# Feed-forward pipeline: down-projection part B reordered, part A additions interleaved with the gate convolution, first tile's value split in halves, block rounding moved

A Trainium2 kernel in raw Bass, reviewed for correctness before it was run.

## The reference

~~~python
import math
import jax, jax.numpy as jnp
from jax import lax
import numpy as np
D_MODEL = 1024
BATCH = 1
SEQ = 1024
DEPTH = 2
HEAD_DIM = 64
A_HEADS = D_MODEL // 4 // HEAD_DIM
A_WIDTH = A_HEADS * HEAD_DIM
B_HEADS = D_MODEL // 2 // (2 * HEAD_DIM)
B_QK = B_HEADS * 2 * HEAD_DIM
B_V = B_HEADS * 2 * HEAD_DIM
C_WIDTH = D_MODEL // 4
MIX_WIDTH = A_WIDTH + B_V + C_WIDTH
IN_COLS = 3 * A_WIDTH + 2 * B_QK + B_V + 3 * C_WIDTH
SPLITS = (A_WIDTH, 2 * A_WIDTH, 3 * A_WIDTH,
          3 * A_WIDTH + B_QK, 3 * A_WIDTH + 2 * B_QK, 3 * A_WIDTH + 2 * B_QK + B_V,
          3 * A_WIDTH + 2 * B_QK + B_V + C_WIDTH, 3 * A_WIDTH + 2 * B_QK + B_V + 2 * C_WIDTH)
DILATED_PATTERNS = ((128, 1), (512, 4), (2048, 16))
Q_BLOCK = 128
CONV_WIDTH = 3
D_FF = ((8 * D_MODEL // 3 + 127) // 128) * 128
ROPE_THETA = 500000.0
ROPE_FRACTION = 4
NORM_EPS = 1e-6
SUBLN_EPS = 1e-5
kernel_name = "hybrid_dilated_diffattn_shortconv_block"
def rms_norm(x, g, eps=NORM_EPS):
    xf = x.astype(jnp.float32)
    y = xf * lax.rsqrt(jnp.mean(xf * xf, axis=-1, keepdims=True) + eps)
    return (y * g.astype(jnp.float32)).astype(x.dtype)
def partial_rope(x, pos):
    e = x.shape[-1]
    r = e // ROPE_FRACTION
    half = r // 2
    inv = ROPE_THETA ** (-(jnp.arange(half, dtype=jnp.float32) * 2.0 / r))
    ang = pos.astype(jnp.float32)[..., None] * inv
    cos = jnp.cos(ang)[:, :, None, :]
    sin = jnp.sin(ang)[:, :, None, :]
    xr = x[..., :r].astype(jnp.float32)
    x1, x2 = xr[..., :half], xr[..., half:]
    rot = jnp.concatenate([x1 * cos - x2 * sin, x1 * sin + x2 * cos], axis=-1).astype(x.dtype)
    return jnp.concatenate([rot, x[..., r:]], axis=-1)
def causal_dwconv(x, w):
    c = x.shape[-1]
    return lax.conv_general_dilated(
        x, w.astype(x.dtype)[:, None, :], window_strides=(1,),
        padding=[(CONV_WIDTH - 1, 0)], dimension_numbers=('NWC', 'WIO', 'NWC'),
        feature_group_count=c)
def dilated_window_branch(q, k, v, window, dilation):
    b, s, h, e = q.shape
    steps = window // dilation
    L = s // dilation
    nblk = -(-L // steps)
    Lp = nblk * steps
    def to_blocks(t):
        t = t.reshape(b, L, dilation, h, t.shape[-1]).transpose(0, 2, 3, 1, 4)
        t = jnp.pad(t, ((0, 0), (0, 0), (0, 0), (0, Lp - L), (0, 0)))
        return t.reshape(b, dilation, h, nblk, steps, t.shape[-1])
    def with_prev(t):
        prev = jnp.pad(t, ((0, 0), (0, 0), (0, 0), (1, 0), (0, 0), (0, 0)))[:, :, :, :-1]
        return jnp.concatenate([prev, t], axis=4)
    qb = to_blocks(q)
    kc = with_prev(to_blocks(k))
    vc = with_prev(to_blocks(v))
    sc = jnp.einsum('brhnqe,brhnke->brhnqk', qb, kc, preferred_element_type=jnp.float32)
    qi = jnp.arange(steps)[:, None]
    kj = jnp.arange(2 * steps)[None, :]
    dist = qi + steps - kj
    key_idx = jnp.arange(nblk)[:, None, None] * steps + kj - steps
    valid = (dist >= 0) & (dist <= steps) & (key_idx >= 0)
    sc = jnp.where(valid, sc, -jnp.inf)
    m = jnp.max(sc, axis=-1, keepdims=True)
    p = jnp.exp(sc - m)
    l = jnp.sum(p, axis=-1, keepdims=True)
    o = jnp.einsum('brhnqk,brhnke->brhnqe', p, vc) / l
    def from_blocks(t):
        f = t.shape[-1]
        t = t.reshape(b, dilation, h, Lp, f)[:, :, :, :L]
        return t.transpose(0, 3, 1, 2, 4).reshape(b, s, h, f)
    return from_blocks(o), from_blocks(m), from_blocks(l)
def dilated_mixture_attention(q, k, v):
    outs = [dilated_window_branch(q, k, v, w, d) for (w, d) in DILATED_PATTERNS]
    m_all = outs[0][1]
    for _, m_i, _ in outs[1:]:
        m_all = jnp.maximum(m_all, m_i)
    num = 0.0
    den = 0.0
    for o_i, m_i, l_i in outs:
        w_i = l_i * jnp.exp(m_i - m_all)
        num = num + w_i * o_i
        den = den + w_i
    return num / den
def differential_attention(q1, q2, k1, k2, v, lam):
    b, s, h, e = q1.shape
    nqb = s // Q_BLOCK
    kpos = jnp.arange(s)
    def blocks(t):
        return t.reshape(b, nqb, Q_BLOCK, h, t.shape[-1]).transpose(1, 0, 2, 3, 4)
    def one_block(args):
        q1b, q2b, i = args
        qpos = i * Q_BLOCK + jnp.arange(Q_BLOCK)
        causal = kpos[None, :] <= qpos[:, None]
        def attn(qb, kk):
            sc = jnp.einsum('bqhe,bkhe->bhqk', qb, kk, preferred_element_type=jnp.float32)
            return jax.nn.softmax(jnp.where(causal, sc, -jnp.inf), axis=-1)
        a = attn(q1b, k1) - lam * attn(q2b, k2)
        return jnp.einsum('bhqk,bkhe->bqhe', a, v)
    o = lax.map(one_block, (blocks(q1), blocks(q2), jnp.arange(nqb)))
    return o.transpose(1, 0, 2, 3, 4).reshape(b, s, h, v.shape[-1])
def hybrid_mixer(h, pos, w_in, lq1, lk1, lq2, lk2, subln_g, conv_w, w_out, layer_idx):
    b, s, _ = h.shape
    proj = h @ w_in
    aq, ak, av, bq, bk, bv, cb, cc, ch = jnp.split(proj, SPLITS, axis=-1)
    scale = HEAD_DIM ** -0.5
    aq = partial_rope(aq.reshape(b, s, A_HEADS, HEAD_DIM), pos) * scale
    ak = partial_rope(ak.reshape(b, s, A_HEADS, HEAD_DIM), pos)
    av = av.reshape(b, s, A_HEADS, HEAD_DIM)
    o_a = dilated_mixture_attention(aq, ak, av).astype(h.dtype).reshape(b, s, A_WIDTH)
    bq = bq.reshape(b, s, B_HEADS, 2, HEAD_DIM)
    bk = bk.reshape(b, s, B_HEADS, 2, HEAD_DIM)
    q1 = partial_rope(bq[:, :, :, 0], pos) * scale
    q2 = partial_rope(bq[:, :, :, 1], pos) * scale
    k1 = partial_rope(bk[:, :, :, 0], pos)
    k2 = partial_rope(bk[:, :, :, 1], pos)
    bv = bv.reshape(b, s, B_HEADS, 2 * HEAD_DIM)
    lam_init = 0.8 - 0.6 * math.exp(-0.3 * layer_idx)
    lam = (jnp.exp(jnp.sum(lq1.astype(jnp.float32) * lk1.astype(jnp.float32)))
           - jnp.exp(jnp.sum(lq2.astype(jnp.float32) * lk2.astype(jnp.float32))) + lam_init)
    o_b = differential_attention(q1, q2, k1, k2, bv, lam)
    o_b = rms_norm(o_b, subln_g, SUBLN_EPS) * (1.0 - lam_init)
    o_b = o_b.astype(h.dtype).reshape(b, s, B_V)
    o_c = cb * causal_dwconv(cc * ch, conv_w)
    return jnp.concatenate([o_a, o_b, o_c], axis=-1) @ w_out
def conv_glu_ffn(h, w_up, conv_w, w_down):
    gu = h @ w_up
    g, u = jnp.split(gu, 2, axis=-1)
    g = causal_dwconv(g, conv_w)
    return (jax.nn.silu(g) * u) @ w_down
def setup_inputs(seed: int = 0) -> dict:
    key = jax.random.key(seed)
    ks = jax.random.split(key, 16)
    def nrm(k, shape, scale):
        return jax.random.normal(k, shape, jnp.float32) * scale
    return {
        "x": nrm(ks[0], (BATCH, SEQ, D_MODEL), 1.0),
        "positions": jnp.tile(jnp.arange(SEQ, dtype=jnp.int32)[None, :], (BATCH, 1)),
        "norm_mix_g": 1.0 + nrm(ks[1], (DEPTH, D_MODEL), 0.05),
        "w_in": nrm(ks[2], (DEPTH, D_MODEL, IN_COLS), D_MODEL ** -0.5),
        "lambda_q1": nrm(ks[3], (DEPTH, HEAD_DIM), 0.1),
        "lambda_k1": nrm(ks[4], (DEPTH, HEAD_DIM), 0.1),
        "lambda_q2": nrm(ks[5], (DEPTH, HEAD_DIM), 0.1),
        "lambda_k2": nrm(ks[6], (DEPTH, HEAD_DIM), 0.1),
        "subln_g": 1.0 + nrm(ks[7], (DEPTH, 2 * HEAD_DIM), 0.05),
        "conv_mix_w": nrm(ks[8], (DEPTH, CONV_WIDTH, C_WIDTH), CONV_WIDTH ** -0.5),
        "w_out": nrm(ks[9], (DEPTH, MIX_WIDTH, D_MODEL), MIX_WIDTH ** -0.5),
        "norm_ffn_g": 1.0 + nrm(ks[10], (DEPTH, D_MODEL), 0.05),
        "w_up": nrm(ks[11], (DEPTH, D_MODEL, 2 * D_FF), D_MODEL ** -0.5),
        "conv_ffn_w": nrm(ks[12], (DEPTH, CONV_WIDTH, D_FF), CONV_WIDTH ** -0.5),
        "w_down": nrm(ks[13], (DEPTH, D_FF, D_MODEL), D_FF ** -0.5),
        "final_g": 1.0 + nrm(ks[14], (D_MODEL,), 0.05),
    }
def reference(x, positions, norm_mix_g, w_in, lambda_q1, lambda_k1, lambda_q2, lambda_k2,
              subln_g, conv_mix_w, w_out, norm_ffn_g, w_up, conv_ffn_w, w_down, final_g):
    h = x
    for layer in range(DEPTH):
        hn = rms_norm(h, norm_mix_g[layer])
        h = h + hybrid_mixer(hn, positions, w_in[layer], lambda_q1[layer], lambda_k1[layer],
                             lambda_q2[layer], lambda_k2[layer], subln_g[layer],
                             conv_mix_w[layer], w_out[layer], layer)
        hn = rms_norm(h, norm_ffn_g[layer])
        h = h + conv_glu_ffn(hn, w_up[layer], conv_ffn_w[layer], w_down[layer])
    return rms_norm(h, final_g)
_drawn_inputs = setup_inputs
def setup_inputs(seed=0):
    import zlib
    import numpy as np
    out = dict(_drawn_inputs(seed))
    spreads = {}
    factors = {}
    for name, (base, spread) in spreads.items():
        noise = np.random.default_rng([zlib.crc32(name.encode()), seed]).standard_normal(out[name].shape)
        drawn = base * np.exp(spread * noise) if base else spread * noise
        out[name] = __import__('jax').numpy.asarray(drawn.astype(out[name].dtype))
    for name, factor in factors.items():
        out[name] = (out[name] * factor).astype(out[name].dtype)
    return out
~~~

## The kernel before

This version passed the check below.

Parts that the change does not touch are left out, as marked.

~~~python
import math
from contextlib import ExitStack
import numpy as np
import concourse.bass as bass
import concourse.mybir as mybir
P = 128
D_MODEL = 1024
SEQ = 1024
DEPTH = 2
HEAD_DIM = 64
A_UNITS = D_MODEL // 4 // P
B_UNITS = D_MODEL // 2 // P
C_UNITS = D_MODEL // 4 // P
D_FF = ((8 * D_MODEL // 3 + 127) // 128) * 128
F_TILES = D_FF // P
KT = D_MODEL // P
QB = SEQ // P
HALF = 512
TAPS = 3
PAD = 16
DILATED = ((128, 1), (512, 4), (2048, 16))
ROPE_DIMS = HEAD_DIM // 4
ROPE_THETA = 500000.0
CHUNKS = P // ROPE_DIMS
CHUNK = SEQ // CHUNKS
NORM_EPS, SUBLN_EPS = 1e-6, 1e-5
SCALE = HEAD_DIM ** -0.5
NEG = -1e30
MIX_UNITS = A_UNITS + B_UNITS + C_UNITS
ATTENDING = A_UNITS + B_UNITS
LAYER_TILES = 4 * MIX_UNITS + 3 * F_TILES
TILES = DEPTH * LAYER_TILES
W_SLOTS = 2
PAIRS = F_TILES // 2
ROWS = KT // 2
PART_A_DOWNS, PART_B_DOWNS = 2 * ROWS, 5 * ROWS
PART_A_ADDS, PART_B_ADDS = 3 * ROWS, 5 * ROWS
PAIR_DOWNS, PAIR_ADDS = PART_A_DOWNS + PART_B_DOWNS, PART_A_ADDS + PART_B_ADDS
DOWNS = (PAIRS - 1) * PAIR_DOWNS + 2 * KT
ADDS = (PAIRS - 1) * PAIR_ADDS + 2 * KT
SUMMED_FFN, SUMMED = 5, 7
ROWS_BY_POOL = ((5, 6, 7), (2, 5))
PLAIN = (("A11", "B11", 0), ("A21", "B11", 1), ("A22", "B21", 1), ("A12", "B21", 0),
         ("A12", "B22", 2), ("A22", "B22", 1), ("A11", "B12", 2), ("A21", "B12", 1))
PLAIN_BLOCKS = ("A11", "A21", "A22", "A12")
STEADY = (("A11", "B11", 0), ("A22", "T4", 1), ("S1", "T1", 2), ("S2", "T2", 3), ("S3", "T3", 0), ("A12", "B21", 3),
          ("S4", "B22", 2))
SECOND = (("A11", "B11", 0), ("A12", "B21", 1), ("S4", "B22", 2), ("S3", "T3", 3), ("S2", "T2", 0), ("S1", "T1", 1),
          ("A22", "T4", 2))
PRODUCTS = len(STEADY)
SUMS = ("S1", "S3", "S2", "S4")
FIRST_SUMMED, GROUP = 2, 4
PAIR_GROUP = 5
SUM_GROUPS = (("up", 0), ("down", 0), ("up", 1), ("up", 2), ("down", 1), ("up", 3), ("up", 4))
SUM_JOBS = tuple((name, j) for first in range(0, len(SUM_GROUPS), 2) for name in SUMS
                 for j in range(first, min(first + 2, len(SUM_GROUPS))))
SUM_STEPS = 22
SUMMED_FIRST = 2 * PRODUCTS
PART_A = (("A11", "B11"), ("S1", "T1"))
PART_B = (("S2", "T2"), ("A12", "B21"), ("S3", "T3"), ("S4", "B22"), ("A22", "T4"))
MADE = [(x, k) for x in ("B11", "B21", "B22", "B12", "T3", "T2", "T4") for k in range(D_MODEL // 2 // P)]
ROUNDED = [(x, k) for x in ("B11", "B21", "B22", "B12") for k in range(D_MODEL // 2 // P)]
ROUNDED += [(x, k) for k in range(D_MODEL // 2 // P) for x in ("T3", "T1")]
ROUNDED += [(x, k) for x in ("T2", "T4") for k in range(D_MODEL // 2 // P)]
RESTED = [(x, k) for x in ("B11", "B21", "B22", "B12", "T3", "T2", "T4") for k in range(D_MODEL // 2 // P)]
LAYER_PRODUCTS = PRODUCTS * F_TILES
HALF_TILE = D_MODEL // 2
W_BLOCKS = 2 * W_SLOTS
TURNED_BLOCK = SUMMED_FIRST + len(PART_A) + PRODUCTS + len(PART_B) + 2
ROUNDED_BY_POOL = PRODUCTS + 3
F_SLOTS = 4
SLOT_ORDER = (2, 3, 1, 0)
RING_SLOTS = (2, 3, 1)
RING_PLACES = 2 * len(RING_SLOTS)
V_CONV_MIX = 0
V_CONV_FFN = V_CONV_MIX + TAPS * C_UNITS
V_NEG_LAM = V_CONV_FFN + TAPS * F_TILES
V_SUBLN_SCALED = V_NEG_LAM + 1
LAY = V_SUBLN_SCALED + 1
V_FFN_G, V_NEXT_G = LAY, LAY + KT
V_SUBLN = V_NEXT_G + KT
V_LAMBDA = V_SUBLN + 1
V_LAM_INIT = V_LAMBDA + 4
V_ONE_LESS = V_LAM_INIT + 1
NV = V_ONE_LESS + 1
TWO_PI = 2 * math.pi
TURN_A = 6.28125
TURN_B = float(np.float32(int((TWO_PI - TURN_A) * 2 ** 20) / 2 ** 20))
TURN_C = TWO_PI - TURN_A - TURN_B
ROUNDER = 1.5 * 2 ** 23
SIN_END = 3.1415925
C0, C1 = ATTENDING, ATTENDING + 1
Q, K, V = 0, 1, 2
GATED_B, GATED_C, GATED_H = 0, 1, 2
BEFORE = ((0, Q), (0, K), (0, V), (1, Q))
DURING = (((1, K), (1, V), (C0, GATED_C), (C0, GATED_H)),
# ... lines 97 to 100 left out
PROJECTIONS = BEFORE + tuple(t for unit in DURING for t in unit)
PROJECTED = 2 * len(PROJECTIONS)
PROJECTED_V = tuple(2 * (PROJECTIONS.index((u, V)) + 1) for u in range(ATTENDING))
FINAL = ATTENDING - 1
EARLY, OPENED = (0, 1, 2), (3, 4)
LATE = (5, 6, 7)
LATE_ORDER = ((5, 0), (6, 0), (7, 0), (7, 1), (6, 1), (5, 1))
NARROW = "narrow"
OUT_TILES = EARLY + OPENED + (NARROW,) + LATE + (LATE[0],)
OUT_ORDER = OPENED + EARLY + LATE
OUT_EARLY = 2 * len(EARLY)
OUT_HALVES = OUT_EARLY + 2 * KT
LAYER_HALVES = PROJECTED + OUT_HALVES
ATTENTION_TILES = len(PROJECTIONS) + len(OUT_TILES)
SPLIT_BY_POOL = (0, 1, 2, 3, C0)
PENULTIMATE = FINAL - 1
MIX_ORDER = SPLIT_BY_POOL + (C1, PENULTIMATE)
# ... lines 118 to 188 left out
def build(nc, x_t, positions, stream, vectors, first_g, rope, identity, causal, dilation, out_t):
    f32, f32r, bf16, i32 = (mybir.dt.float32, mybir.dt.float32r, mybir.dt.bfloat16, mybir.dt.int32)
    ALU, ACT = mybir.AluOpType, mybir.ActivationFunctionType
    saved_h = nc.dram_tensor("saved_h", (D_MODEL, SEQ), f32, kind="Internal").ap()
    saved_tables = nc.dram_tensor("saved_tables", (2, P, SEQ), f32, kind="Internal").ap()
    summed = nc.dram_tensor("summed", (DEPTH, len(SUMS), F_TILES, P, HALF), f32, kind="Internal").ap()
    summed_downs = nc.dram_tensor("summed_downs", (DEPTH, len(SUMS), PAIRS, P, HALF), f32, kind="Internal").ap()
# ... lines 196 to 198 left out
    with ctx:
        def sbuf(name, shape, dtype=f32):
            return ctx.enter_context(nc.sbuf_tensor(name, shape, dtype))
        def sem(name):
            return ctx.enter_context(nc.semaphore(name))
        def shared(*tensors):
            with ExitStack() as scope:
                return [scope.enter_context(nc.sbuf_tensor(*tensor)) for tensor in tensors]
# ... lines 207 to 241 left out
        ps = ctx.enter_context(nc.psum_tensor("ps", [P, 8, HALF], f32))
# ... lines 243 to 274 left out
        PROJ, SCORE, TURNED, HEAD = 0, 2, 6, 7
        CHAINED, SINGLE = (4, 5, 6, 7), (0, 1, 3, 2)
        UP_ADDED = (5, 6, 6, 7)
        SPARE = SCORE + 2
        IDLE = (SCORE + 1, SCORE + 3)
        ROW_BANKS, RING = (4, 5, 6, 7, 0, 1, 3, 2), (4, 5, 0, 1)
        UNREAD, LAST_AGAIN = 6, 7
        NORM, THIRD, LAST_SQUARES = (SCORE, SCORE + 1), (TURNED, HEAD), (TURNED, HEAD)
        CHAIN = (4, 5, 6, 7)
        ADDED_UP = {0: 3, 1: 4, 3: 6, 2: 7}
        OPEN_BANKS = {OPENED[0]: (PROJ, PROJ + 1), OPENED[1]: (SCORE, SCORE + 2)}
# ... lines 286 to 291 left out
        def heads_of(u):
            return final_heads if u == FINAL else heads
        def gain_of(layer, column, m):
            return vec[:, layer, column + m:column + m + 1]
        stage_full = [sem(f"stage_full{s}") for s in range(F_SLOTS)]
# ... lines 297 to 335 left out
        roots_ready = sem("roots_ready")
        heads_ready, heads_turned, mix_kept = sem("heads_ready"), sem("heads_turned"), sem("mix_kept")
        conv_done = sem("conv_done")
        mix_by_pool, mix_hi_done, mix_lo_done = sem("mix_by_pool"), sem("mix_hi_done"), sem("mix_lo_done")
        final_hi, final_lo = sem("final_hi"), sem("final_lo")
        penultimate_hi, penultimate_lo = sem("penultimate_hi"), sem("penultimate_lo")
        last_silu, last_value, last_hi, last_lo = sem("last_silu"), sem("last_value"), sem("last_hi"), sem("last_lo")
        value_ready, hi_ready, mix_ready = sem("value_ready"), sem("hi_ready"), sem("mix_ready")
        gate_ready, gate_used = sem("gate_ready"), sem("gate_used")
        conv_ready, silu_done = sem("conv_ready"), sem("silu_done")
        out_ready, out_done = sem("out_ready"), sem("out_done")
        scaled_ready, out_by_pool = sem("scaled_ready"), sem("out_by_pool")
        block = ctx.enter_context(nc.Block())
# ... lines 349 to 396 left out
        def wait_used(engine, layer, n):
# ... lines 398 to 400 left out
            else:
                engine.wait_ge(down_done, layer * DOWNS + count)
        def step_of(layer, u, i):
            return (layer * ATTENDING + u) * QB + i
# ... lines 405 to 540 left out
        def _(pool):
# ... lines 542 to 721 left out
            for layer in range(DEPTH):
# ... lines 723 to 738 left out
                for what, n in feed_forward():
                    pair = (n - 1) // 2
                    if what == "down":
                        later_weights(4)
                    elif what == "part_a":
                        if n == 0:
                            later_weights(1)
                            form_t1(layer, 0)
                            later_weights(1)
                            rest_t1(layer, 0)
                        else:
                            later_weights(2)
                    elif what == "part_b":
                        rest_t2(layer, n)
                        rest_t4(layer, n)
                        later_weights(4)
                    elif n == 0:
# ... lines 756 to 775 left out
        def _(pe):
# ... lines 777 to 785 left out
            def ready(n):
                pe.wait_ge(w_ready, n + 1)
                return slot_of(n)
            def next_block():
                n = block_at[0]
                block_at[0] += 1
# ... lines 792 to 840 left out
            def product(x, b, fresh=None):
                n = next_block()
                pe.wait_ge(block_ready, n + 1)
                rows_of_product(n, x, b, fresh).then_inc(product_done, 1)
            def first_products(layer):
# ... lines 846 to 848 left out
                for i, (a, x, b) in enumerate(PLAIN):
                    pe.wait_ge(block_ready, blocks[a] + 1)
                    if i < 2:
                        take_bank(b)
# ... lines 853 to 871 left out
            def products(layer, f):
                before, pair = PRODUCTS * (layer * F_TILES + f), (f - 2) // 2
                added = layer * ADDS + pair * PAIR_ADDS
                for _, x, b in STEADY:
                    if x == "T3":
                        pe.wait_ge(first_kept, layer * F_TILES + f + 1)
                    elif x == "B21":
                        pe.wait_ge(combined, before + 1)
                    elif x == "B22":
                        pe.wait_ge(combined, before + 5)
                    elif f % 2 == 0:
                        pe.wait_ge(add_done, added + 1 + 2 * (SINGLE.index(b) + 1))
                    else:
                        pe.wait_ge(add_done, added + PART_A_ADDS + 3 * ROWS + SINGLE.index(b) + 1)
                    product(x, b)
            def down_row(n, x, m, b, start):
                columns = slice(m * P, (m + 1) * P)
                hi, lo = mixed_halves[x]
                pe.matmul(bank(b), block_of(w_hi, n)[:, columns], hi, start=start, stop=False, skip_group_check=True)
                pe.matmul(bank(b), block_of(w_hi, n)[:, columns], lo, start=False, stop=False, skip_group_check=True)
                pe.matmul(bank(b), block_of(w_lo, n)[:, columns], hi, start=False, stop=True, skip_group_check=True)\
                  .then_inc(down_done, 1)
            def part_a(layer, pair):
                added, done = layer * ADDS + pair * PAIR_ADDS, layer * (PAIRS - 1) + pair
                a11, s1 = next_block(), next_block()
                pe.wait_ge(block_ready, a11 + 1)
                pe.wait_ge(b1_rested, done + 1)
                for m, b in enumerate(CHAINED):
                    if pair:
                        pe.wait_ge(add_done, added - ROWS + m + 1)
                    down_row(a11, "B11", m, b, True)
                pe.wait_ge(block_ready, s1 + 1)
                pe.wait_ge(t_rested, 4 * done + 1)
                for m, b in enumerate(SINGLE):
                    pe.wait_ge(combined, PRODUCTS * (layer * F_TILES + 2 * pair + 1) + UP_ADDED[m])
                    down_row(s1, "T1", m, b, True)
            def part_b(layer, pair):
                added, done = layer * ADDS + pair * PAIR_ADDS, layer * (PAIRS - 1) + pair
                here = added + PART_A_ADDS
                s2, a12, s3, s4, a22 = (next_block() for _ in range(5))
                pe.wait_ge(block_ready, s2 + 1)
                pe.wait_ge(t_rested, 4 * done + 3)
                for m, b in enumerate(CHAINED):
                    pe.wait_ge(add_done, added + (1 + 2 * ROWS + m if m else 1))
                    down_row(s2, "T2", m, b, False)
                pe.wait_ge(block_ready, a12 + 1)
                pe.wait_ge(b2_rested, done + 1)
                for m, b in enumerate(SINGLE):
                    pe.wait_ge(combined, PRODUCTS * (layer * F_TILES + 2 * pair + 2) + UP_ADDED[m])
                    down_row(a12, "B21", m, b, True)
                pe.wait_ge(block_ready, s3 + 1)
                for m, b in enumerate(CHAINED):
                    pe.wait_ge(add_done, here + m + 1)
                    down_row(s3, "T3", m, b, False)
                pe.wait_ge(block_ready, s4 + 1)
                for m, b in enumerate(SINGLE):
                    pe.wait_ge(add_done, here + ROWS + m + 1)
                    down_row(s4, "B22", m, b, True)
                pe.wait_ge(block_ready, a22 + 1)
                pe.wait_ge(t_rested, 4 * done + 4)
                for m, b in enumerate(CHAINED):
                    pe.wait_ge(add_done, here + 2 * ROWS + m + 1)
                    down_row(a22, "T4", m, b, False)
            def last_down(layer):
# ... lines 936 to 939 left out
                pe.wait_ge(mix_ready, layer + 1)
                pe.wait_ge(add_done, half_added(layer, 0, 0) - 1)
                for f in range(2):
                    if f:
                        pe.wait_ge(last_lo, 2 * layer + 1)
                    for m, b in enumerate(ROW_BANKS):
                        if m % (KT // 2) == 0:
                            pe.wait_ge(block_ready, blocks[m // (KT // 2) * 2 + f] + 1)
                        if f == 0 and b in ADDED_UP:
                            pe.wait_ge(combined, PRODUCTS * ((layer + 1) * F_TILES - 1) + ADDED_UP[b])
                        ended = part(f, m, 0, b)
                        if f:
                            ended.then_inc(down_done, 1)
                last = layer == DEPTH - 1
                pe.wait_ge(last_lo, 2 * (layer + 1))
                for m in range(KT):
# ... lines 956 to 963 left out
                    if last and m >= len(RING):
                        pe.wait_ge(add_done, half_added(layer, m - len(RING), 1))
                    else:
                        pe.wait_ge(add_done, half_added(layer, ROW_BANKS.index(b), 0))
                    for f in range(2):
                        ended = part(f, m, 1, b)
                    ended.then_inc(down_done, 1)
                if last:
                    sum_end(1)
# ... lines 973 to 985 left out
            def sum_end(t):
                def add(rows, out):
                    for b in range(QB // 2):
                        block_of_t = slice(t * HALF + b * P, t * HALF + (b + 1) * P)
# ... lines 990 to 1263 left out
        def _(act):
# ... lines 1265 to 1281 left out
            def keep_first_product(layer, f):
                if f > 1:
                    act.wait_ge(value_ready, layer * (F_TILES - 1) + f)
                act.wait_ge(product_done, PRODUCTS * (layer * F_TILES + f) + 1)
                out = q_next[:, 0:HALF] if f > 1 else padded[:, PAD:PAD + HALF]
# ... lines 1287 to 1292 left out
            def prepare_ffn(layer):
                done = layer * LAYER_HALVES + PROJECTED + OUT_EARLY
                for p, m in enumerate(OUT_ORDER[:-len(LATE)]):
                    for t in range(2):
                        act.wait_ge(evac_done, done + 2 * p + t + 1)
                        square_tile(squares[1][p][:, halves_of_t[t]], m, t)
                def square_late(n):
                    m, t = LATE_ORDER[n]
                    act.wait_ge(evac_done, done + 2 * (KT - len(LATE)) + n + 1)
                    p = OUT_ORDER.index(m)
                    square_tile(squares[1][p][:, halves_of_t[t]] if p < KT - 1 else bank(LAST_SQUARES[t]), m, t)
                def round_row(x, k):
                    if x == "T1":
                        act.wait_ge(t1_made, layer * KT // 2 + k + 1)
                        act.wait_ge(xn_ready, made(layer, "T3", k))
                    else:
                        act.wait_ge(xn_ready, made(layer, x, k))
# ... lines 1310 to 1319 left out
                for k in range(KT // 2):
                    act.wait_ge(b_lo_ready, rested(layer, "B21", k))
                    act.activation(kept_b21[:, k, :], raw("B21", k), ACT.Copy).then_inc(b21_kept, 1)
                round_row("B22", 0)
                round_row("B22", 1)
# ... lines 1325 to 1339 left out
                act.activation(k_next[:, :], padded[:, PAD:], ACT.Copy, scale=gain_of(layer, V_CONV_FFN, 2))\
                   .then_inc(gate_used, 1)
                round_blocks(2)
                act.wait_ge(conv_ready, seen(conv_ready))
                act.sem_inc(first_kept, 1)
                keep_first_product(layer, 1)
                act.activation(k_next[:, :], k_next[:, :], ACT.Silu).then_inc(silu_done, 1)
                round_row("T4", 0)
                round_row("T4", 1)
                round_blocks(1)
                round_row("T4", 2)
                round_row("T4", 3)
            def prepare_next(layer):
                for t in range(2):
                    for m in range(KT):
                        act.wait_ge(add_done, half_added(layer, m, t))
                        head_tile(m, t, gain_of(layer, V_NEXT_G, m))
                    for m in range(KT):
                        square_tile(squares[0][m][:, halves_of_t[t]], m, t)
            def prepare_last():
                layer = DEPTH - 1
                for t in range(2):
                    for m in range(KT):
                        act.wait_ge(add_done, half_added(layer, m, t))
                        square_tile(squares[0][m][:, halves_of_t[t]], m, t)
                        if t and m == KT - 2:
                            keep_rstd(2 * DEPTH, 0)
                    for n, m in enumerate(ROWS_BY_POOL[t]):
                        act.activation(scaled[t][n], h[:, m, halves_of_t[t]], ACT.Copy,
                                       scale=gain_of(layer, V_NEXT_G, m)).then_inc(scaled_ready, 1)
                act.wait_ge(spread_again, 1)
                act.activation(last_rstd[:, HALF:], bank(LAST_AGAIN), ACT.Copy).then_inc(rstd_ready, 1)
# ... lines 1372 to 1395 left out
            def keep_first(layer):
                part = halves_of_t[0]
                act.wait_ge(first_rotated, 2 * layer + 1)
                act.activation(q_split[low, 0, part], q_next[low, part], ACT.Copy).then_inc(first_hi_kept, 1)
                act.activation(q_split[high, 1, part], q_next[high, part], ACT.Copy).then_inc(first_hi_kept, 1)
                act.wait_ge(first_rotated, 2 * layer + 2)
                act.activation(k_twice[high, 0, part], k_next[low, part], ACT.Copy).then_inc(first_hi_kept, 1)
# ... lines 1403 to 1444 left out
            def attention(layer):
# ... lines 1446 to 1474 left out
                keep_mix(layer, FINAL)
            def conv_center(out, tap):
                act.wait_ge(gate_ready, seen(gate_ready))
                act.activation(out, padded[:, PAD:], ACT.Copy, scale=tap).then_inc(gate_used, 1)
            def round_blocks(count):
                for _ in range(count):
                    layer, n = divmod(block_at[0], blocks_of_layer)
# ... lines 1482 to 1490 left out
            def center(layer, f):
                done = layer * (PAIRS - 1) + (f - 1) // 2
                if f == F_TILES - 1:
                    act.wait_ge(mix_ready, layer + 1)
                elif f % 2:
                    act.wait_ge(b1_rested, done + 1)
                    act.wait_ge(t_formed, 4 * done + 1)
                elif f:
                    act.wait_ge(b2_rested, done + 1)
                    act.wait_ge(t_formed, 4 * done + 4)
                conv_center(k_next[:, :], gain_of(layer, V_CONV_FFN + TAPS * f, 2))
            def silu():
                act.wait_ge(conv_ready, seen(conv_ready))
                act.activation(k_next[:, :], k_next[:, :], ACT.Silu).then_inc(silu_done, 1)
            def keep_value(f, out, used):
                act.wait_ge(value_ready, seen(value_ready))
                act.wait_ge(down_done, used)
                act.activation(out, k_next[:, :], ACT.Copy).then_inc(hi_ready, 1)
            def last_halves(layer):
                act.wait_ge(conv_ready, seen(conv_ready))
                for t in halves_of_t:
                    act.activation(k_next[:, t], k_next[:, t], ACT.Silu).then_inc(last_silu, 1)
                act.wait_ge(down_done, layer * DOWNS + (PAIRS - 1) * PAIR_DOWNS)
                for n, t in enumerate(halves_of_t):
                    act.wait_ge(last_value, 2 * layer + n + 1)
                    act.activation(mix_hi[1][:, t], k_next[:, t], ACT.Copy).then_inc(last_hi, 1)
            def keep_first_value(layer, pair):
                act.wait_ge(value_ready, seen(value_ready))
                if pair:
                    act.wait_ge(down_done, layer * DOWNS + pair * PAIR_DOWNS)
                act.activation(mixed_halves["B11"][0], k_next[:, 0:HALF], ACT.Copy).then_inc(hi_ready, 1)
                act.activation(mixed_raw["B12"], k_next[:, HALF:], ACT.Copy).then_inc(b12_kept, 1)
            def round_formed(layer, pair, x):
                done = layer * (PAIRS - 1) + pair
                act.wait_ge(t_formed, 4 * done + ("T1", "T2", "T3", "T4").index(x) + 1)
                by = -1.0 if x == "T2" else 1.0
                act.activation(mixed_halves[x][0], mixed_raw[x], ACT.Copy, scale=by).then_inc(t_rounded, 1)
            def negate_t2(layer, pair):
                done = layer * (PAIRS - 1) + pair
                act.wait_ge(t_formed, 4 * done + 4)
                act.wait_ge(t_rounded, 4 * done + 2)
                act.activation(mixed_raw["T2"], mixed_raw["T2"], ACT.Copy, scale=-1.0).then_inc(t2_negated, 1)
            def hidden(layer, f):
                pair = (f - 1) // 2
# ... lines 1535 to 1538 left out
                    round_blocks(1)
                    round_formed(layer, 0, "T1")
                    round_blocks(1)
                    center(layer, f)
                    round_blocks(2)
                elif f % 2 == 0:
                    round_blocks(2)
                    keep_value(f - 1, mix_hi[0], layer * DOWNS + pair * PAIR_DOWNS + PART_A_DOWNS)
                    keep_first_product(layer, f)
                    round_blocks(1)
                    round_formed(layer, pair, "T2")
                    round_formed(layer, pair, "T3")
                    round_blocks(1)
# ... lines 1552 to 1588 left out
            for layer in range(DEPTH):
                keep_rstd(2 * layer, 0)
                keep_rstd(2 * layer, 1)
                attention(layer)
                prepare_ffn(layer)
                for what, n in feed_forward():
                    if what == "up":
                        hidden(layer, n)
                    elif what == "part_a":
                        round_blocks(2)
                        silu()
                    elif what == "part_b":
                        silu()
                        round_blocks(5)
                    else:
                        last_halves(layer)
# ... lines 1605 to 1608 left out
        def _(dve):
# ... lines 1610 to 1622 left out
            def absorb(t, order, g_of):
                for m in order:
                    dve.wait_ge(x_hi_ready, seen(x_hi_ready))
                    dve.scalar_tensor_tensor(x_lo[:, m, halves_of_t[t]], h[:, m, halves_of_t[t]], g_of(m),
                                             x_hi[:, m, halves_of_t[t]].bitcast(f32),
                                             ALU.mult, ALU.subtract).then_inc(x_lo_ready, 1)
            def add_row(m, b, rows, t, taken):
                row = h[:, rows + m, halves_of_t[t]]
                if taken:
                    dve.tensor_tensor(row, row, bank(b), ALU.subtract).then_inc(add_done, 1)
                else:
                    dve.tensor_tensor(row, bank(b), row, ALU.add).then_inc(add_done, 1)
            def add_rows(banks, out):
                for m, b in enumerate(banks):
                    dve.wait_ge(down_done, downs[0] + 1)
                    add_row(m, b, *out)
                    downs[0] += 1
            def add_part_a():
                dve.wait_ge(down_done, downs[0] + 1)
                add_row(0, CHAINED[0], 0, 0, False)
                for m, b in enumerate(SINGLE):
                    dve.wait_ge(down_done, downs[0] + ROWS + m + 1)
                    add_row(m, b, ROWS, 1, False)
                    add_row(m, b, 0, 1, True)
                for m, b in enumerate(CHAINED[1:], 1):
                    add_row(m, b, 0, 0, False)
                downs[0] += PART_A_DOWNS
            def add_part_b():
                add_rows(CHAINED, (0, 1, False))
                add_rows(SINGLE, (0, 0, False))
                add_rows(CHAINED, (ROWS, 1, True))
                add_rows(SINGLE, (0, 1, False))
                add_rows(CHAINED, (ROWS, 0, True))
            def rest_of_first():
                dve.wait_ge(hi_ready, seen(hi_ready))
                hi, lo = mixed_halves["B11"]
# ... lines 1659 to 1662 left out
            def add_half(t, m, b):
                dve.wait_ge(down_done, downs[0] + 1)
                dve.tensor_tensor(h[:, m, halves_of_t[t]], bank(b), h[:, m, halves_of_t[t]], ALU.add)\
                   .then_inc(add_done, 1)
                downs[0] += 1
            def rsqrt(sums, width, eps, room, others=None):
                mean, t, y = room
                if others is None:
                    dve.tensor_scalar(mean, sums, 1.0 / width, eps, ALU.mult, ALU.add).then_inc(dve_seq, 1)
                else:
                    dve.scalar_tensor_tensor(mean, sums, 1.0 / width, others, ALU.mult, ALU.add).then_inc(dve_seq, 1)
                dve.wait_ge(dve_seq, seen(dve_seq))
                dve.tensor_scalar(y.bitcast(i32), mean.bitcast(i32), 1, None, ALU.arith_shift_right)\
# ... lines 1676 to 1680 left out
                for _ in range(3):
# ... lines 1682 to 1684 left out
                    dve.wait_ge(dve_seq, seen(dve_seq))
                    dve.scalar_tensor_tensor(y, t, 1.5, y, ALU.add, ALU.mult).then_inc(dve_seq, 1)
                    dve.wait_ge(dve_seq, seen(dve_seq))
                return y
            def partial(norm, t, first):
# ... lines 1690 to 1692 left out
                for m in range(first, KT):
# ... lines 1694 to 1696 left out
                    if m < KT - 1:
                        added.then_inc(dve_seq, 1)
                        dve.wait_ge(dve_seq, seen(dve_seq))
                added.then_inc(partial_ready, 1)
            def first_sums():
                n = QB // 2
# ... lines 1703 to 1917 left out
            def first_blocks(layer):
# ... lines 1919 to 1925 left out
                def form(x, k, ahead, other, op):
                    dve.wait_ge(b_lo_ready, rested(layer, ahead, k))
                    dve.wait_ge(xn_ready, made(layer, other, k))
                    by = kept_b21[:, k, :] if other == "B21" else raw(other, k)
                    dve.tensor_tensor(raw(x, k), raw(ahead, k), by, op).then_inc(xn_ready, 1)
                def rest(x, k):
                    dve.wait_ge(b_hi_ready, rounded(layer, x, k))
# ... lines 1933 to 1957 left out
                roots(1, others)
                dve.wait_ge(b_lo_ready, rested(layer, "B21", rows[-1]))
                dve.wait_ge(spread_done, 2 * norm + 2)
                take("B22", 0)
# ... lines 1962 to 1978 left out
                dve.sem_inc(conv_ready, 1)
                form("T4", 0, "T2", "B21", ALU.subtract)
                form("T4", 1, "T2", "B21", ALU.subtract)
                dve.wait_ge(first_out, 4 * (layer + 1))
                dve.sem_inc(combined, PRODUCTS)
                sums[0] += PRODUCTS
                value()
                add_product(layer, 1, 2, padded[:, PAD:PAD + HALF], 1, q_next[:, 0:HALF], first_kept)
                form("T4", 2, "T2", "B21", ALU.subtract)
                form("T4", 3, "T2", "B21", ALU.subtract)
                low_gates, high_ups = padded[:, PAD:PAD + HALF], q_next[:, HALF:]
                add_product(layer, 1, 5, low_gates, 0, low_gates)
                add_product(layer, 1, 5, low_gates, 2, high_ups)
                for k in rows:
                    rest("T4", k)
# ... lines 1994 to 2004 left out
            def add_product(layer, f, n, other, b, out, kept=None, taken=False):
# ... lines 2006 to 2014 left out
                elif taken:
                    dve.scalar_tensor_tensor(out, bank(b), -1.0, other, ALU.mult, ALU.add).then_inc(combined, 1)
                else:
                    dve.tensor_tensor(out, bank(b), other, ALU.add).then_inc(combined, 1)
                sums[0] += 1
            def combine(layer, f):
# ... lines 2021 to 2037 left out
                    convolve_gates(layer, f)
                    dve.sem_inc(conv_ready, 1)
                    add_product(layer, f, 7, high_ups, 2, high_ups)
            def convolve_gates(layer, f):
                dve.wait_ge(gate_used, seen(gate_used))
                for back in (1, 2):
                    tap = gain_of(layer, V_CONV_FFN + TAPS * f, TAPS - 1 - back)
                    dve.scalar_tensor_tensor(k_next[:, :], padded[:, PAD - back:PAD - back + SEQ], tap,
                                             k_next[:, :], ALU.mult, ALU.add).then_inc(dve_seq, 1)
                    dve.wait_ge(dve_seq, seen(dve_seq))
            def value():
                dve.wait_ge(silu_done, seen(silu_done))
                dve.wait_ge(combined, sums[0])
                dve.tensor_tensor(k_next[:, :], k_next[:, :], q_next[:, :], ALU.mult).then_inc(dve_seq, 1)
                dve.wait_ge(dve_seq, seen(dve_seq))
                dve.sem_inc(value_ready, 1)
            def last_halves(layer):
                for n, t in enumerate(halves_of_t):
                    dve.wait_ge(last_silu, 2 * layer + n + 1)
                    dve.wait_ge(combined, sums[0])
                    dve.tensor_tensor(k_next[:, t], k_next[:, t], q_next[:, t], ALU.mult).then_inc(last_value, 1)
                for n, t in enumerate(halves_of_t):
                    dve.wait_ge(last_hi, 2 * layer + n + 1)
# ... lines 2061 to 2065 left out
            def feed(layer):
                for what, n in feed_forward():
                    if what == "up":
                        if n == 0:
                            first_blocks(layer)
                        elif n == 1:
                            second_tile(layer)
                        else:
                            combine(layer, n)
                    elif what == "part_a":
                        add_part_a()
                        convolve_gates(layer, 2 * n + 1)
                        dve.sem_inc(conv_ready, 1)
                        value()
                        rest_of_second()
                    elif what == "part_b":
                        add_part_b()
                        value()
                        if n < PAIRS - 2:
# ... lines 2085 to 2089 left out
            def next_norm(layer):
                dve.wait_ge(add_done, (layer + 1) * ADDS - 2 * KT)
                for t in range(2):
                    for m, b in enumerate(ROW_BANKS):
# ... lines 2094 to 2099 left out
            def last_norm():
# ... lines 2101 to 2106 left out
                def add_ends(some):
                    for m in some:
                        add_half(1, m, RING[m % len(RING)])
                dve.wait_ge(add_done, DEPTH * ADDS - 2 * KT)
                for m, b in enumerate(ROW_BANKS):
                    add_half(0, m, b)
# ... lines 2113 to 2123 left out
            def angles():
# ... lines 2125 to 2130 left out
                dve.wait_ge(dve_seq, seen(dve_seq))
                dve.tensor_scalar(turns, turns, ROUNDER, None, ALU.add).then_inc(dve_seq, 1)
                dve.wait_ge(dve_seq, seen(dve_seq))
                dve.tensor_scalar(turns, turns, -ROUNDER, None, ALU.add).then_inc(dve_seq, 1)
                dve.wait_ge(dve_seq, seen(dve_seq))
                for part in (TURN_A, TURN_B, TURN_C):
                    dve.scalar_tensor_tensor(angle, turns, -part, angle, ALU.mult, ALU.add).then_inc(dve_seq, 1)
                    dve.wait_ge(dve_seq, seen(dve_seq))
                dve.tensor_scalar(angle, angle, -SIN_END, SIN_END, ALU.max, ALU.min).then_inc(dve_seq, 1)
# ... lines 2140 to 2226 left out
def kernel(x, positions, norm_mix_g, w_in, lambda_q1, lambda_k1, lambda_q2, lambda_k2, subln_g, conv_mix_w,
# ... lines 2228 to 2250 left out
    rope = np.stack([np.tile(freq, 2), np.repeat([-1.0, 1.0], half)], axis=1).astype(np.float32)
# ... lines 2252 to 2265 left out
    ins = [nc.dram_tensor(n, a.shape, mybir.dt.from_np(a.dtype), kind="ExternalInput").ap() for n, a in arrays.items()]
    out = nc.dram_tensor("out_t", (D_MODEL, SEQ), mybir.dt.float32, kind="ExternalOutput").ap()
# ... lines 2268 to 2271 left out
~~~

## The change

The change aims to keep TensorE busier in the Strassen-Winograd feed-forward. Part B issues A12·B21, whose operand is ready earlier, ahead of S2·T2. Part A's residual additions free the single PSUM banks first and let the convolution taps start between them. For the first tile, SiLU and the gate-times-up product run per sequence half so that the second tile's accumulation starts sooner, and weight rounding around the first part A moves to match.

~~~diff
--- before.py
+++ after.py
@@ -56,9 +56,9 @@
                  for j in range(first, min(first + 2, len(SUM_GROUPS))))
 SUM_STEPS = 22
 SUMMED_FIRST = 2 * PRODUCTS
 PART_A = (("A11", "B11"), ("S1", "T1"))
-PART_B = (("S2", "T2"), ("A12", "B21"), ("S3", "T3"), ("S4", "B22"), ("A22", "T4"))
+PART_B = (("A12", "B21"), ("S2", "T2"), ("S3", "T3"), ("S4", "B22"), ("A22", "T4"))
 MADE = [(x, k) for x in ("B11", "B21", "B22", "B12", "T3", "T2", "T4") for k in range(D_MODEL // 2 // P)]
 ROUNDED = [(x, k) for x in ("B11", "B21", "B22", "B12") for k in range(D_MODEL // 2 // P)]
 ROUNDED += [(x, k) for k in range(D_MODEL // 2 // P) for x in ("T3", "T1")]
 ROUNDED += [(x, k) for x in ("T2", "T4") for k in range(D_MODEL // 2 // P)]
@@ -338,8 +338,9 @@
         conv_done = sem("conv_done")
         mix_by_pool, mix_hi_done, mix_lo_done = sem("mix_by_pool"), sem("mix_hi_done"), sem("mix_lo_done")
         final_hi, final_lo = sem("final_hi"), sem("final_lo")
         penultimate_hi, penultimate_lo = sem("penultimate_hi"), sem("penultimate_lo")
+        first_silu, first_value = sem("first_silu"), sem("first_value")
         last_silu, last_value, last_hi, last_lo = sem("last_silu"), sem("last_value"), sem("last_hi"), sem("last_lo")
         value_ready, hi_ready, mix_ready = sem("value_ready"), sem("hi_ready"), sem("mix_ready")
         gate_ready, gate_used = sem("gate_ready"), sem("gate_used")
         conv_ready, silu_done = sem("conv_ready"), sem("silu_done")
@@ -741,12 +742,12 @@
                     if what == "down":
                         later_weights(4)
                     elif what == "part_a":
                         if n == 0:
-                            later_weights(1)
                             form_t1(layer, 0)
                             later_weights(1)
                             rest_t1(layer, 0)
+                            later_weights(1)
                         else:
                             later_weights(2)
                     elif what == "part_b":
                         rest_t2(layer, n)
@@ -879,9 +880,9 @@
                         pe.wait_ge(combined, before + 1)
                     elif x == "B22":
                         pe.wait_ge(combined, before + 5)
                     elif f % 2 == 0:
-                        pe.wait_ge(add_done, added + 1 + 2 * (SINGLE.index(b) + 1))
+                        pe.wait_ge(add_done, added + 2 * (SINGLE.index(b) + 1))
                     else:
                         pe.wait_ge(add_done, added + PART_A_ADDS + 3 * ROWS + SINGLE.index(b) + 1)
                     product(x, b)
             def down_row(n, x, m, b, start):
@@ -907,26 +908,26 @@
                     down_row(s1, "T1", m, b, True)
             def part_b(layer, pair):
                 added, done = layer * ADDS + pair * PAIR_ADDS, layer * (PAIRS - 1) + pair
                 here = added + PART_A_ADDS
-                s2, a12, s3, s4, a22 = (next_block() for _ in range(5))
-                pe.wait_ge(block_ready, s2 + 1)
-                pe.wait_ge(t_rested, 4 * done + 3)
-                for m, b in enumerate(CHAINED):
-                    pe.wait_ge(add_done, added + (1 + 2 * ROWS + m if m else 1))
-                    down_row(s2, "T2", m, b, False)
+                a12, s2, s3, s4, a22 = (next_block() for _ in range(5))
                 pe.wait_ge(block_ready, a12 + 1)
                 pe.wait_ge(b2_rested, done + 1)
                 for m, b in enumerate(SINGLE):
                     pe.wait_ge(combined, PRODUCTS * (layer * F_TILES + 2 * pair + 2) + UP_ADDED[m])
                     down_row(a12, "B21", m, b, True)
+                pe.wait_ge(block_ready, s2 + 1)
+                pe.wait_ge(t_rested, 4 * done + 3)
+                for m, b in enumerate(CHAINED):
+                    pe.wait_ge(add_done, added + 2 * ROWS + m + 1)
+                    down_row(s2, "T2", m, b, False)
                 pe.wait_ge(block_ready, s3 + 1)
                 for m, b in enumerate(CHAINED):
-                    pe.wait_ge(add_done, here + m + 1)
+                    pe.wait_ge(add_done, here + ROWS + m + 1)
                     down_row(s3, "T3", m, b, False)
                 pe.wait_ge(block_ready, s4 + 1)
                 for m, b in enumerate(SINGLE):
-                    pe.wait_ge(add_done, here + ROWS + m + 1)
+                    pe.wait_ge(add_done, here + m + 1)
                     down_row(s4, "B22", m, b, True)
                 pe.wait_ge(block_ready, a22 + 1)
                 pe.wait_ge(t_rested, 4 * done + 4)
                 for m, b in enumerate(CHAINED):
@@ -1342,9 +1343,10 @@
                 round_blocks(2)
                 act.wait_ge(conv_ready, seen(conv_ready))
                 act.sem_inc(first_kept, 1)
                 keep_first_product(layer, 1)
-                act.activation(k_next[:, :], k_next[:, :], ACT.Silu).then_inc(silu_done, 1)
+                for t in halves_of_t:
+                    act.activation(k_next[:, t], k_next[:, t], ACT.Silu).then_inc(first_silu, 1)
                 round_row("T4", 0)
                 round_row("T4", 1)
                 round_blocks(1)
                 round_row("T4", 2)
@@ -1493,8 +1495,9 @@
                 if f == F_TILES - 1:
                     act.wait_ge(mix_ready, layer + 1)
                 elif f % 2:
                     act.wait_ge(b1_rested, done + 1)
+                    act.wait_ge(b12_kept, done + 1)
                     act.wait_ge(t_formed, 4 * done + 1)
                 elif f:
                     act.wait_ge(b2_rested, done + 1)
                     act.wait_ge(t_formed, 4 * done + 4)
@@ -1541,9 +1544,10 @@
                     round_blocks(1)
                     center(layer, f)
                     round_blocks(2)
                 elif f % 2 == 0:
-                    round_blocks(2)
+                    if f > 2:
+                        round_blocks(2)
                     keep_value(f - 1, mix_hi[0], layer * DOWNS + pair * PAIR_DOWNS + PART_A_DOWNS)
                     keep_first_product(layer, f)
                     round_blocks(1)
                     round_formed(layer, pair, "T2")
@@ -1594,9 +1598,9 @@
                 for what, n in feed_forward():
                     if what == "up":
                         hidden(layer, n)
                     elif what == "part_a":
-                        round_blocks(2)
+                        round_blocks(4 if n == 0 else 2)
                         silu()
                     elif what == "part_b":
                         silu()
                         round_blocks(5)
@@ -1636,21 +1640,33 @@
                 for m, b in enumerate(banks):
                     dve.wait_ge(down_done, downs[0] + 1)
                     add_row(m, b, *out)
                     downs[0] += 1
-            def add_part_a():
-                dve.wait_ge(down_done, downs[0] + 1)
-                add_row(0, CHAINED[0], 0, 0, False)
-                for m, b in enumerate(SINGLE):
+            def add_part_a(layer, pair):
+                def add_shared(m):
                     dve.wait_ge(down_done, downs[0] + ROWS + m + 1)
-                    add_row(m, b, ROWS, 1, False)
-                    add_row(m, b, 0, 1, True)
-                for m, b in enumerate(CHAINED[1:], 1):
+                    add_row(m, SINGLE[m], ROWS, 1, False)
+                    add_row(m, SINGLE[m], 0, 1, True)
+                f = 2 * pair + 1
+                if pair:
+                    dve.wait_ge(gate_used, seen(gate_used))
+                    tap(layer, f, 1)
+                    add_shared(0)
+                    tap(layer, f, 2)
+                    dve.sem_inc(conv_ready, 1)
+                    for m in range(1, ROWS):
+                        add_shared(m)
+                else:
+                    for m in range(ROWS):
+                        add_shared(m)
+                    convolve_gates(layer, f)
+                    dve.sem_inc(conv_ready, 1)
+                for m, b in enumerate(CHAINED):
                     add_row(m, b, 0, 0, False)
                 downs[0] += PART_A_DOWNS
             def add_part_b():
+                add_rows(SINGLE, (0, 0, False))
                 add_rows(CHAINED, (0, 1, False))
-                add_rows(SINGLE, (0, 0, False))
                 add_rows(CHAINED, (ROWS, 1, True))
                 add_rows(SINGLE, (0, 1, False))
                 add_rows(CHAINED, (ROWS, 0, True))
             def rest_of_first():
@@ -1981,10 +1997,17 @@
                 form("T4", 1, "T2", "B21", ALU.subtract)
                 dve.wait_ge(first_out, 4 * (layer + 1))
                 dve.sem_inc(combined, PRODUCTS)
                 sums[0] += PRODUCTS
-                value()
+                low_t, high_t = halves_of_t
+                dve.wait_ge(first_silu, 2 * layer + 1)
+                dve.tensor_tensor(k_next[:, low_t], k_next[:, low_t], q_next[:, low_t], ALU.mult).then_inc(first_value, 1)
+                dve.wait_ge(first_value, 2 * layer + 1)
                 add_product(layer, 1, 2, padded[:, PAD:PAD + HALF], 1, q_next[:, 0:HALF], first_kept)
+                dve.wait_ge(first_silu, 2 * (layer + 1))
+                dve.tensor_tensor(k_next[:, high_t], k_next[:, high_t], q_next[:, high_t], ALU.mult).then_inc(first_value, 1)
+                dve.wait_ge(first_value, 2 * (layer + 1))
+                dve.sem_inc(value_ready, 1)
                 form("T4", 2, "T2", "B21", ALU.subtract)
                 form("T4", 3, "T2", "B21", ALU.subtract)
                 low_gates, high_ups = padded[:, PAD:PAD + HALF], q_next[:, HALF:]
                 add_product(layer, 1, 5, low_gates, 0, low_gates)
@@ -2040,12 +2063,14 @@
                     add_product(layer, f, 7, high_ups, 2, high_ups)
             def convolve_gates(layer, f):
                 dve.wait_ge(gate_used, seen(gate_used))
                 for back in (1, 2):
-                    tap = gain_of(layer, V_CONV_FFN + TAPS * f, TAPS - 1 - back)
-                    dve.scalar_tensor_tensor(k_next[:, :], padded[:, PAD - back:PAD - back + SEQ], tap,
-                                             k_next[:, :], ALU.mult, ALU.add).then_inc(dve_seq, 1)
-                    dve.wait_ge(dve_seq, seen(dve_seq))
+                    tap(layer, f, back)
+            def tap(layer, f, back):
+                by = gain_of(layer, V_CONV_FFN + TAPS * f, TAPS - 1 - back)
+                dve.scalar_tensor_tensor(k_next[:, :], padded[:, PAD - back:PAD - back + SEQ], by,
+                                         k_next[:, :], ALU.mult, ALU.add).then_inc(dve_seq, 1)
+                dve.wait_ge(dve_seq, seen(dve_seq))
             def value():
                 dve.wait_ge(silu_done, seen(silu_done))
                 dve.wait_ge(combined, sums[0])
                 dve.tensor_tensor(k_next[:, :], k_next[:, :], q_next[:, :], ALU.mult).then_inc(dve_seq, 1)
@@ -2072,11 +2097,9 @@
                             second_tile(layer)
                         else:
                             combine(layer, n)
                     elif what == "part_a":
-                        add_part_a()
-                        convolve_gates(layer, 2 * n + 1)
-                        dve.sem_inc(conv_ready, 1)
+                        add_part_a(layer, n)
                         value()
                         rest_of_second()
                     elif what == "part_b":
                         add_part_b()
~~~

## The check

The check is the build for the chip, then a run in the instruction-level simulator with its race detector on. The run must end, and the outputs must be finite and agree with the reference within bounds. The ways it can end:

A. it passes
B. a data race: two accesses to the same memory (SBUF, PSUM or DRAM) that nothing orders, a PSUM bank conflict among them
C. a semaphore race: a wait that different increments can meet, or an increment or clear that is not ordered with a wait and can change what the wait sees
D. deadlock or hang: instructions wait on each other for ever, whether the build finds the cycle, the simulator stops, or the run times out
E. NaN or inf turns up in an output or on the way
F. wrong values: finite, but they differ from the reference by more than the check allows
G. a read of memory that was never written or still holds another tile's data, or an access out of bounds
H. the build refuses the kernel: no space, an operand or instruction that the hardware rules do not allow, or a check of the builder such as low-precision accumulation
I. the chip stops the program with an error

## The review, before the run

**Part A addition counts.** `add_part_a` now makes eight shared adds (`added+1..8`) and then four chained adds (`added+9..12`). That is 12 in all, equal to `PART_A_ADDS`.
- Tile products of even `f` wait for `added + 2 * (SINGLE.index(b) + 1)`. Banks 0, 1, 3, 2 give 2, 4, 6, 8, which is the second read of each bank.
- S2·T2 waits for `added + 2 * ROWS + m + 1` = `added+9+m`, the read of that chained bank.
- The chained adds have no `down_done` wait of their own. `downs[0] + ROWS + m + 1` already covers all four A11 rows, because PE finishes in order.

**Part B counts.** The DVE order is singles (`here+1..4`), chained (5..8), chained (9..12), singles (13..16), chained (17..20).
- S3 waits `here + ROWS + m + 1`, S4 waits `here + m + 1`, and A22 keeps `2 * ROWS`.
- Odd tiles keep `3 * ROWS`. All of these match, and PE's `down_done` order matches the DVE loop.

**Residual rows, same-engine read after write.**
- `h[m, t1]`: U2 is added at `here+5+m` and S4·B22 at `here+13+m`. PE waited for `here+8` in S3 before S4, so the two are ordered.
- `h[m, t0]`: A11·B11 is added at `added+9+m`, and A12·B21 is now the next add. PE no longer waits on `add_done` past `added+8` before A12.
- The order for that second row comes from elsewhere. `value()` waits on `dve_seq` from a later DVE instruction, and A12 waits on `combined` from later DVE adds. Either covers the earlier adds if one engine's instructions complete in order.
- The unchanged code already relies on in-order completion: in `down_row` only the third matmul increments, although `lo` is read by the second.

**First tile in halves.**
- ACT increments `first_silu` twice per layer. DVE waits for `2 * layer + 1` and `2 * (layer + 1)`.
- `add_product` overwrites `q_next` low only after `first_value` confirms the low multiply. The later write to `q_next` high follows the second `first_value` wait.
- `value_ready` is still raised once, after both halves, so `keep_first_value` sees a whole `k_next`.
- The old `silu_done` increment and its `seen` call go together, so that count stays aligned.
- The dropped `combined` wait only confirmed the DVE's own `sem_inc`.

**Taps.** Both paths of `add_part_a` call `seen(gate_used)` once. Each `tap` waits on `dve_seq`, so `conv_ready` follows the second tap. The chained and shared adds do not touch `k_next` or `padded`.

**k_next reuse.** With `form_t1` now ahead of `later_weights(1)`, an indirect order between ACT's B12 copy and `center` may be gone. The new `act.wait_ge(b12_kept, done + 1)` closes it. The count is right: one copy per pair, ten pairs per layer.

**Rounding and deadlock.** ACT totals are unchanged: 2+2 becomes 4+0 for the first pair, and Pool still does two.
- `W_BLOCKS` is 4. If ACT's rounding reaches the blocks the counts suggest, the last of the four waits for PE to finish the second product of tile 2.
- That product needs `added+4`, which DVE reaches without SiLU.
- PE's first SiLU-dependent wait in tile 2 is `first_kept` at T3, the fifth product.
- Pool must also have supplied that block's low part before any operation that needs tile 1's value. Those Pool lines are not shown.

**Block order.** A blocks keep their order among themselves, and so do S blocks. Only A12 and S2 swap, in the table and in `part_b` alike. S2 is needed one block later, which is safe for the summed DRAM copy.

**Numerics.** The order of the fp32 additions into each element does not change.

**Least trusted.** The four roundings before the first `silu()` against Pool's unseen order come first. The A11 to A12 additions into `h[m, t0]`, which have lost their direct `add_done` link, come next.

Chances: A 0.77, B 0.08, C 0.03, D 0.08, E 0.005, F 0.02, G 0.005, H 0.008, I 0.002.

Forecast: A

## The result

The version passed the check. It also gave the right result on a Trainium2 chip.

## An earlier try

An earlier version of this change failed with a data race:

~~~text
RaceCondition: Single-core race (core 0)
WRITE(k_next) without proper synchronization with prior op READ(k_next) which is Activation instruction #463, but this WRITE is only synchronized with Activation instructions through #462.
Prior Instruction I-19153 : ACT Activation out=[dt.float32@mix_raw_set+3584:[[4096, 128], [1, 512]]] in=[dt.float32@k_next_set+512:[[1024, 128], [1, 512]], 0, 1, 0] func=ActivationFunctionType.Copy  update:S[b12_kept]++1
Current Instruction I-19165 : ACT Activation wait:S[gate_ready]>=1 out=[dt.float32@k_next_set:[[1024, 128], [1, 1024]]] in=[dt.float32@padded_set+16:[[1040, 128], [1, 1024]], 0, dt.float32@vec_set+11:[[194, 128], [1, 1]], 0] func=ActivationFunctionType.Copy  update:S[gate_used]++1
~~~

From that version to this one:

~~~diff
--- before.py
+++ after.py
@@ -1490,18 +1490,19 @@
                         act.wait_ge(block_in[r % RING_PLACES], block_loaded(layer, r))
                     wait_used(act, layer, n - (2 if n in (TURNED_BLOCK, TURNED_BLOCK + 1) else W_BLOCKS))
                     act.activation(block_of(w_hi, at), raw_block(layer, n), ACT.Copy).then_inc(block_hi, 1)
             def center(layer, f):
                 done = layer * (PAIRS - 1) + (f - 1) // 2
                 if f == F_TILES - 1:
                     act.wait_ge(mix_ready, layer + 1)
                 elif f % 2:
                     act.wait_ge(b1_rested, done + 1)
+                    act.wait_ge(b12_kept, done + 1)
                     act.wait_ge(t_formed, 4 * done + 1)
                 elif f:
                     act.wait_ge(b2_rested, done + 1)
                     act.wait_ge(t_formed, 4 * done + 4)
                 conv_center(k_next[:, :], gain_of(layer, V_CONV_FFN + TAPS * f, 2))
             def silu():
                 act.wait_ge(conv_ready, seen(conv_ready))
                 act.activation(k_next[:, :], k_next[:, :], ACT.Silu).then_inc(silu_done, 1)
             def keep_value(f, out, used):
~~~

## Which parts matter

Each of these was run through the same check:

- the change without its part at lines 911 to 928 (from `s2, a12, s3, s4, a22 = (next_block() for _ in range(5))`) of the kernel before: failed with a data race ("PsumBankConflict: PSUM bank conflict (core 0): DVE READ(ps) and the earlier PE WRITE(ps) both use PSUM bank 0, partitions 0-31, and nothing orders them: the earlier instruction is PE instruction #2828 and engine DVE is only synchronized with PE instructions through #2816. Two engines may not access one 2048-byte PSUM bank within the same 32-partition quadrant at the same time, reads included and whether or not their bytes overlap (here partitions 0-127 on PE and 0-127 on DVE): the bank is one single-ported RAM per partition and the hardware does not arbi")

## Why

**The change holds because each reordered producer had its consumer's waits reordered with it, and one order that was lost was put back by name.** Two runs settle two of the places.

**k_next and the B12 copy (settled by the earlier try).** `keep_first_value` ends with two copies out of `k_next`: one raises `hi_ready`, the next raises `b12_kept`.
- The race report names the second copy as the prior read: it reads `k_next_set+512`, 512 wide, and updates `b12_kept`.
- The racing write reads its tap at `vec_set+11`. V_CONV_FFN is 6, so 6 + 3f + 2 = 11 gives f = 1 in layer 0. It is `center(0, 1)`, where `done` is 0.
- The waits before that write in that try, on `b1_rested`, `t_formed` and `gate_ready`, reached only ACT instruction #462, one short of #463.
- The only line added since is `act.wait_ge(b12_kept, done + 1)`, and the version now passes.
- Both accesses are on ACT, so program order alone did not satisfy the detector.
- A likely reason the kernel before needed no such wait is that Pool ran `later_weights(1)` before `form_t1`. That body is left out, so this is an inference.

**Part B on PE and DVE (settled by the run with a part left out).** The DVE counts `down_done` and takes the singles first: `add_rows(SINGLE, (0, 0, False))`. PE must therefore issue A12 on the single banks first.
- With the old PE body, the first four increments come from S2 on banks 4 to 7. The first wait of the DVE is then met by S2's first row, and it reads bank 0.
- The distance in the report fits. A row is three matmuls. After S2's first row come nine more for S2 and three for A12's first row, 12 in all, and #2828 − #2816 = 12.
- In the shipped version, `a12, s2, s3, s4, a22 = (next_block() for _ in range(5))`, the `PART_B` table and `add_part_b` all agree.

**Part B bank release.** The first eight adds are now singles 1..4 and chained 5..8, so S3 waits for `here + ROWS + m + 1` and S4 for `here + m + 1`. Had S3 kept `here + m + 1`, adds from the single banks would have met its wait while the DVE could still be reading a chained bank (not run alone).

**Part A bank release.** There are eight shared adds and then four chained ones, 12 in all, equal to `PART_A_ADDS`.
- Even tiles wait for 2, 4, 6, 8, which is the second read of each single bank. The old value, one higher, would have released each bank later, not sooner (not run).
- S2 waits for `added + 2 * ROWS + m + 1`, the read of its own chained bank. The old special case for m = 0, `added + 1`, would now count a shared add.

**Residual rows.** A11 and A12 both add into `h[m, t0]` on the DVE with no direct `add_done` link. Between them `value()` waits on `dve_seq`, and PE's A12 rows wait on `combined`, which later DVE adds raise. The detector's message counts order as a prefix of an engine's instructions ("through #462"), so by its account either wait covers the earlier adds.

**First tile in halves.** `first_silu` and `first_value` rise twice per layer, and the waits are 2·layer + 1 and 2·(layer + 1). The low half of `q_next` is overwritten only after `dve.wait_ge(first_value, 2 * layer + 1)`. `value_ready` still rises once, after both halves. Dropping either wait was not run.

**Block rounding.** ACT's total stays four: `round_blocks(4 if n == 0 else 2)` pairs with `if f > 2`. The run ended, so no cycle arose. The lines that would show the margin, in `later_weights` and `feed_forward`, are left out. Neither run isolates this part, the part A interleaving or the split halves.

## On a chip

This version also gave the right result on a Trainium2 chip, so little is left open for these inputs. That result does not show every timing: the Trainium skill's "VectorE: DVE Perf Modes" says a Vector read straight after a Vector write can be stale without a semaphore, and the order of the `h` rows rests on waits several instructions away.

## The review in hindsight

The forecast was right, and two of its steps match the runs. On `k_next` reuse, the review saw that moving `form_t1` ahead of `later_weights(1)` might remove an indirect order, and it closed the suspicion with the line `act.wait_ge(b12_kept, done + 1)`. The earlier try failed for want of exactly that line. On block order, it checked that A12 and S2 swap "in the table and in `part_b` alike" and that the DVE loop matches PE's `down_done` order. The run with the old PE body shows what a mismatch costs.

It gave its least trust to the four roundings before the first `silu()`. No trouble appeared there, and the Pool lines needed to decide it are left out, so the doubt was fair. It compared PE's `down_done` order with the DVE loop, which is the right check, but did not say that S2's `down_done` increments would satisfy the DVE's waits for the single banks if the orders disagreed. That is the failure the partial run showed.

## What to carry to other kernels

When one engine counts another's completions with a running total, reorder both loops together or make each wait name the count of the row it reads: the count does not say which bank was finished. The partial run read bank 0 on the strength of a row written elsewhere, and the Trainium skill's "PSUM — Partial Sum Buffer" says the hardware does not arbitrate such a conflict. When work is moved on a third engine, list the buffers whose reuse depended on the old order and check that, for each, a wait before the reuse covers the last reader on every engine that reads it, even where reader and writer share an engine (there a wait or an explicit drain). A wait that covers the copy just before the last reader is one instruction short.
